# A change to a kernel

A Trainium2 kernel in Tile. Each change is traced through the code before it is run; then its result is given, and at the end why.

## The inputs

From the reference program:

~~~python
D_MODEL = 1024
BATCH = 1
SEQ = 256
DEPTH = 2
GRID_W = 64
CTX_LEN = 256
CHUNK = 64
MIX_W = D_MODEL
N_BRANCH = 3
RET_HEADS = 4
RET_DK = 256
RET_DV = MIX_W // RET_HEADS
MLSTM_HEADS = 4
MLSTM_DK = 128
MLSTM_DV = MIX_W // MLSTM_HEADS
GDN_HEADS = 8
GDN_DK = 128
GDN_DV = MIX_W // GDN_HEADS
CONV_K = 5
D_FF = 4 * D_MODEL
ROPE_BASE = 10000.0
LN_EPS = 1e-5
RMS_EPS = 1e-6
DN_ALPHA = (2 * DEPTH) ** 0.25
DN_BETA = (8 * DEPTH) ** -0.25
RET_WIDTHS = (RET_HEADS * RET_DK, RET_HEADS * RET_DK, MIX_W, MIX_W)
MLSTM_WIDTHS = (MLSTM_HEADS * MLSTM_DK, MLSTM_HEADS * MLSTM_DK, MIX_W, MIX_W, 2 * MLSTM_HEADS, 2 * MLSTM_HEADS)
GDN_QKV_W = 2 * GDN_HEADS * GDN_DK + MIX_W
GDN_WIDTHS = (GDN_QKV_W, MIX_W, 2 * GDN_HEADS, 2 * GDN_HEADS)
GATE_W = N_BRANCH * D_MODEL
GROUP_WIDTHS = (sum(RET_WIDTHS), sum(MLSTM_WIDTHS), sum(GDN_WIDTHS), GATE_W)
IN_DIM = sum(GROUP_WIDTHS)
kernel_name = 'hybrid_ret_mlstm_gdn_prefix_block'
_drawn_inputs = setup_inputs
def setup_inputs(seed: int = 0) -> dict:
    key = jax.random.key(seed)
    ks = jax.random.split(key, 24)
    f32 = jnp.float32
    def nrm(k, shape, scale):
        return jax.random.normal(k, shape, f32) * scale
    ret_h = jnp.arange(RET_HEADS, dtype=f32)
    ret_base = jnp.log(-jnp.log1p(-(2.0 ** (-5.0 - ret_h))))
    dt_init = jnp.exp(jax.random.uniform(ks[12], (DEPTH, 2, GDN_HEADS), f32, np.log(1e-3), np.log(1e-1)))
    return {
        'x': nrm(ks[0], (BATCH, SEQ, D_MODEL), 1.0),
        'c': nrm(ks[1], (BATCH, D_MODEL), 1.0),
        'ctx': nrm(ks[2], (BATCH, CTX_LEN, D_MODEL), 1.0),
        'c_ctx': nrm(ks[3], (D_MODEL,), 1.0),
        'w_ada': nrm(ks[4], (DEPTH, D_MODEL, 6 * D_MODEL), D_MODEL ** -0.5),
        'b_ada': nrm(ks[5], (DEPTH, 6 * D_MODEL), 0.02),
        'w_in': nrm(ks[6], (DEPTH, D_MODEL, IN_DIM), D_MODEL ** -0.5),
        'conv_w': nrm(ks[7], (DEPTH, CONV_K, GDN_QKV_W), CONV_K ** -0.5),
        'ret_decay': ret_base + nrm(ks[8], (DEPTH, 2, RET_HEADS), 0.05),
        'mlstm_i_bias': nrm(ks[9], (DEPTH, 2, MLSTM_HEADS), 0.1),
        'mlstm_f_bias': jnp.linspace(3.0, 6.0, MLSTM_HEADS, dtype=f32) + nrm(ks[10], (DEPTH, 2, MLSTM_HEADS), 0.1),
        'gdn_a_log': jnp.log(jax.random.uniform(ks[11], (DEPTH, 2, GDN_HEADS), f32, 1.0, 16.0)),
        'gdn_dt_bias': dt_init + jnp.log(-jnp.expm1(-dt_init)),
        'mlstm_norm_w': 1.0 + nrm(ks[13], (DEPTH, MIX_W), 0.02),
        'gdn_norm_w': 1.0 + nrm(ks[14], (DEPTH, GDN_DV), 0.02),
        'w_branch': nrm(ks[15], (DEPTH, N_BRANCH, MIX_W, D_MODEL), MIX_W ** -0.5),
        'w_out': nrm(ks[16], (DEPTH, D_MODEL, D_MODEL), D_MODEL ** -0.5 * DN_BETA),
        'ln1_g': 1.0 + nrm(ks[17], (DEPTH, D_MODEL), 0.02),
        'ln1_b': nrm(ks[18], (DEPTH, D_MODEL), 0.02),
        'w_mlp1': nrm(ks[19], (DEPTH, D_MODEL, D_FF), D_MODEL ** -0.5),
        'w_mlp2': nrm(ks[20], (DEPTH, D_FF, D_MODEL), D_FF ** -0.5 * DN_BETA),
        'ln2_g': 1.0 + nrm(ks[21], (DEPTH, D_MODEL), 0.02),
        'ln2_b': nrm(ks[22], (DEPTH, D_MODEL), 0.02),
    }
def setup_inputs(seed=0):
    import zlib
    import numpy as np
    out = dict(_drawn_inputs(seed))
    spreads = {}
    factors = {'mlstm_i_bias': 8.0, 'mlstm_norm_w': 30.277, 'gdn_norm_w': 23.047}
    for name, (base, spread) in spreads.items():
        noise = np.random.default_rng([zlib.crc32(name.encode()), seed]).standard_normal(out[name].shape)
        drawn = base * np.exp(spread * noise) if base else spread * noise
        out[name] = jnp.asarray(drawn.astype(out[name].dtype))
    for name, factor in factors.items():
        out[name] = (out[name] * factor).astype(out[name].dtype)
    return out
~~~

## The kernel

This version passes the check below. Parts that the changes do not touch are left out, as marked.

~~~python
import math
from contextlib import ExitStack, nullcontext
import numpy as np
import concourse.bass as bass
import concourse.tile as tile
from concourse import mybir
F32 = mybir.dt.float32
F32R = mybir.dt.float32r
BF16 = mybir.dt.bfloat16
AF = mybir.ActivationFunctionType
ALU = mybir.AluOpType
DEPTH = 2
D = 1024
L = 512
NT = 4
ALPHA = (2 * DEPTH) ** 0.25
LN_EPS = 1e-5
RMS_EPS = 1e-6
C_RET = 0
C_ML = 4096
C_GDN = 7184
C_GATE = 11312
NEG = -1e30
_INS = ['x', 'c', 'ctx', 'c_ctx', 'w_ada', 'b_ada', 'w_in', 'conv_w', 'ret_decay', 'mlstm_i_bias',
        'mlstm_f_bias', 'gdn_a_log', 'gdn_dt_bias', 'mlstm_norm_w', 'gdn_norm_w', 'w_branch', 'w_out',
        'ln1_g', 'ln1_b', 'w_mlp1', 'w_mlp2', 'ln2_g', 'ln2_b']
def shape_constants():
    import ml_dtypes
    f = np.float32
    k = {}
    i = np.arange(128)
    up = (i[:, None] <= i[None, :]).astype(f)
    misc = np.stack([np.eye(128, dtype=f), up, up.T.copy(), np.ones((128, 128), f)], 1)
    k['misc'] = np.ascontiguousarray(misc)
    b = np.zeros((128, 3, 128), f)
    b[:, 0] = np.eye(128)
    b[:, 1] = np.where(up > 0, 0.0, NEG)
    b[:, 2] = np.where(up.T > 0, 0.0, NEG)
    k['miscb'] = b.astype(ml_dtypes.bfloat16)
    upm, lom = up > 0, up.T > 0
    mm = np.zeros((6, 128, 128), f)
    for li, sz in enumerate((16, 32, 64)):
        blk, pair = i // sz, i // (2 * sz)
        same = blk[:, None] == blk[None, :]
        odd = (blk % 2 == 1)[:, None]
        mm[2 * li] = (pair[:, None] == pair[None, :]) & ~same
        mm[2 * li + 1] = same & np.where(odd, upm, lom)
    k['mmask'] = np.ascontiguousarray(mm.transpose(1, 0, 2)).astype(ml_dtypes.bfloat16)
    u = np.arange(384) - 128
    v = (u[None, :] - i[:, None]).astype(f)
    toep = np.stack([np.maximum(v, 0), np.maximum(-v, 0), 256 + v, 256 - v, (v == 0).astype(f)], 1)
    k['toep'] = np.ascontiguousarray(toep.astype(f))
    fr = (f(10000.0) ** (-np.arange(64, dtype=f) / f(64))).astype(f)
    il = np.arange(256)
    rope = np.zeros((128, 2, 2, 256), f)
    for ax, pos in enumerate((il // 64, il % 64)):
        ang = (pos.astype(f)[None, :] * fr[:, None]).astype(f)
        c, s = np.cos(ang).astype(f), np.sin(ang).astype(f)
        rope[:, ax, 0] = np.concatenate([c, c], 0)
        rope[:, ax, 1] = np.concatenate([s, -s], 0)
    k['rope'] = rope
    sel = np.zeros((4, 32, 4, 2), f)
    for j in range(4):
        sel[j, [0, 2, 4], j, 0] = 1
        sel[j, [1, 3, 4], j, 1] = 1
    k['sel5'] = sel.reshape(128, 8)
    rows = np.zeros((128, 24), f)
    for j in range(24):
        r = j if j < 16 else 48 + j
        rows[r, j] = rows[r + 32, j] = 1
    k['rows'] = rows
    sg = np.zeros((128, 4), f)
    sg[0:16, 0] = 1.0
    sg[32:40, 0] = -1.0
    sg[32:36, 1] = 1.0
    sg[36:40, 2] = 1.0
    sg[:, 3] = -0.5
    k['sgn'] = sg
    return k
class Net:
    def __init__(self, ctx, tc, I, out, K):
        self.tc, self.nc, self.I, self.out, self.K = tc, tc.nc, I, out, K
        self.uid = 0
        P = lambda n, **kw: ctx.enter_context(tc.tile_pool(name=n, bufs=1, **kw))
        self.sb = P("sb")
        self.ps = P("ps", space=bass.MemoryType.PSUM)
        self.dr = P("dr", space=bass.MemoryType.DRAM)
        self.consts()
    BUFS = dict(raw=3, wh=3, wl=3, ci=2, p=16, t=3, b=6, s1=5, s2=3, mg=8, v=3, my=2, vi=4,
                V=2, cR=2, cX=2, cXd=2, cS=4, sm=20)
    def T(self, tag, shape=(128, 512), dt=F32, bufs=None):
        self.uid += 1
        return self.sb.tile(list(shape), dt, name=f"{tag}_{self.uid}", tag=tag,
                            bufs=bufs or self.BUFS.get(tag, 1))
    PB = dict(mm=2, tr=2, gr=2, ch=2)
    def PS(self, tag, shape=(128, 512)):
        self.uid += 1
        return self.ps.tile(list(shape), F32, name=f"ps{tag}_{self.uid}", tag="ps" + tag, bufs=self.PB[tag])
    def act(self, out, in_, func=AF.Identity, scale=1.0, bias=0.0, accum=None):
        if accum is None:
            return self.nc.scalar.activation(out, in_, func, bias=bias, scale=scale)
        else:
            return self.nc.scalar.activation(out, in_, func, bias=bias, scale=scale, accum_out=accum)
    def tt(self, out, a, b, op=ALU.mult, eng=None):
        (eng or self.nc.vector).tensor_tensor(out, a, b, op=op)
    def ts(self, out, a, s1, s2=None, op0=ALU.mult, op1=None, eng=None):
        if op1 is None:
            (eng or self.nc.vector).tensor_scalar(out, a, s1, None, op0=op0)
        else:
            (eng or self.nc.vector).tensor_scalar(out, a, s1, s2, op0=op0, op1=op1)
    def stt(self, out, a, s, b, op0=ALU.mult, op1=ALU.add):
        self.nc.vector.scalar_tensor_tensor(out, a, s, b, op0=op0, op1=op1)
    def tp(self, out, in_, ident=None):
        self.nc.tensor.transpose(out, in_, ident if ident is not None else self.ident)
    def mm(self, out, lhsT, rhs, start=True, stop=True):
        self.nc.tensor.matmul(out, lhsT, rhs, start=start, stop=stop)
    def consts(self):
        nc, K = self.nc, self.K
        m = self.T("kmisc", (128, 4, 128))
        nc.sync.dma_start(m, K['misc'])
        self.ident, self.tri_u, self.tri_l, self.ones = (m[:, j, :] for j in range(4))
        self.sel5 = self.T("ksel", (128, 8))
        nc.sync.dma_start(self.sel5, K['sel5'])
        self.sgn = self.T("ksgn", (128, 4))
        nc.sync.dma_start(self.sgn, K['sgn'])
        self.mhalf = self.sgn[:, 3:4]
        rw = self.T("krw", (128, 24))
        nc.sync.dma_start(rw, K['rows'])
        self.rows = self.T("krows", (128, 24), F32R)
        nc.scalar.copy(self.rows, rw)
        self.tri = [self.tri_u, self.tri_l]
        self.modc = {}
        self.early = 0
    def consts2(self):
        nc, K = self.nc, self.K
        mb = self.T("kmiscb", (128, 3, 128), BF16)
        nc.sync.dma_start(mb, K['miscb'])
        self.identb = mb[:, 0, :]
        self.negm = [mb[:, 1, :], mb[:, 2, :]]
        mk = self.T("kmmask", (128, 6, 128), BF16)
        nc.sync.dma_start(mk, K['mmask'])
        self.mmask = mk
        self.aident = self.T("kaid", (128, 128))
        self.ts(self.aident, self.ident, ALPHA)
        zrow = self.T("p", (128, 512))
        nc.gpsimd.memset(zrow, 0.0)
        self.imgs = []
        for j in range(2):
            im = self.dr.tile([4, 129, 128], F32, name=f"img{j}", tag=f"img{j}", bufs=1)
            nc.sync.dma_start(im[:, 0:128, :].rearrange("u p i -> p u i"), zrow.rearrange("p (u i) -> p u i", u=4))
            self.imgs.append(im)
        self.img_n = 0
    @staticmethod
    def diag(t):
        return bass.AP(tensor=t.tensor, offset=t.offset, ap=[[2064, 32], [128, 16], [1, 16]])
    def rpow(self, out, in_, eps, n):
        self.ts(out, in_, eps, op0=ALU.add)
        e = self.mhalf
        if n > 1:
            e = e.to_broadcast([128, n]) if len(out.shape) == 2 else None
        self.tt(out, out, e, op=ALU.pow, eng=self.nc.gpsimd)
    def split(self, hi, lo, src):
        self.nc.scalar.copy(hi, src)
        self.tt(lo, src, hi.bitcast(F32), op=ALU.subtract)
    def W(self, ap, nk=8):
        n = ap.shape[1]
        raw = self.T("raw", (128, nk, n))
        self.nc.sync.dma_start(raw, ap.rearrange("(k p) n -> p k n", p=128))
        return self.wsplit(raw)
    def wsplit(self, raw):
        hi = self.T("wh", raw.shape, F32R)
        lo = self.T("wl", raw.shape, F32R)
        n = raw.shape[1] // 4 if raw.shape[1] > 2 else 1
        for j in range(raw.shape[1] // n):
            s = slice(j * n, (j + 1) * n)
            self.split(hi[:, s], lo[:, s], raw[:, s])
        return hi, lo
    def mm3(self, ps, w, xs, t0=0, n=L, clear=True):
        hi, lo = w
        xh, xl = xs
# ... lines 181 to 190 left out
    def mm3_all(self, w, xs):
        ps = self.PS("gr" if self.early == 1 else "mm")
        if self.early:
            self.early -= 1
            first = self.whole(self.mm3(ps[:, 0:256], w, xs, 0, 256))
            with self.tc.issue_after(first.ins):
                self.whole(self.mm3(ps[:, 256:], w, xs, 256, 256, clear=False))
        else:
            yield from self.mm3(ps, w, xs)
        return ps
    def projg(self, ap, xs, t0=0, t1=L):
        n = t1 - t0
        w = self.W(ap)
        if n == L:
            return (yield from self.mm3_all(w, xs))
        ps = self.PS("mm")[:, :n]
        yield from self.mm3(ps, w, xs, t0, n)
        return ps
    def proj(self, *a):
        return self.whole(self.projg(*a))
    COL = 1 / 2400
    MM = 128 * 4 * COL
    @staticmethod
    def whole(gen):
        while True:
            try:
                next(gen)
            except StopIteration as e:
                return e.value
    def start(self, gen, delay=0.0):
        th = [self.clk + delay, gen]
        self.threads.append(th)
        return th
    def pump(self):
        i = 0
        while i < len(self.threads):
            th = self.threads[i]
            i += 1
            if th[0] <= self.clk:
                r = next(th[1], None)
                i = 0
                if r is None:
                    self.threads.remove(th)
                else:
                    self.clk += r[0]
                    th[0] = self.clk + r[1]
    def stream(self, gen):
        for c in gen:
            self.clk += c[0] if isinstance(c, tuple) else c
            self.pump()
    def drain_all(self):
        while self.threads:
            self.drain(self.threads[0])
    def drain(self, th):
        while th in self.threads:
            self.clk = max(self.clk, min(x[0] for x in self.threads))
            self.pump()
    def cond(self):
        nc, I = self.nc, self.I
        cr = self.T("sc1", (16, 128))
        nc.sync.dma_start(cr[0:8, :], I['c'].rearrange("o (k p) -> (o k) p", p=128))
        nc.sync.dma_start(cr[8:16, :], I['c_ctx'].rearrange("(k p) -> k p", p=128))
        th = self.T("jk", (16, 128))
        self.act(th, cr, AF.Tanh, scale=0.5)
        self.stt(cr, th, 1.0, cr, op0=ALU.add, op1=ALU.mult)
        self.ts(cr, cr, 0.5)
        ps = self.PS("tr")[:, :16]
        self.tp(ps, cr, self.ident[:16, :16])
        cs = self.T("cs", (128, 16))
        self.nc.vector.tensor_copy(cs, ps)
        c4 = self.T("c4", (128, 8, 4), F32R)
        v = cs.rearrange("p (w k) -> p k w", w=2)
        c4v = c4.rearrange("p k (h w) -> p k h w", h=2)
        nc.scalar.copy(c4v[:, :, 0, :], v)
        self.tt(c4v[:, :, 1, :], v, c4v[:, :, 0, :].bitcast(F32), op=ALU.subtract)
        self.c4 = c4
        c2 = self.T("c2", (128, 8, 2))
        self.nc.vector.tensor_copy(c2, v)
        self.c2 = c2
    def ada(self, l, sec, half=None, exact=False, bank="mm", gap=0.0, tag="raw", after=None):
        nc, I = self.nc, self.I
        if (l, sec) not in self.modc:
# ... lines 273 to 309 left out
    def feed(self, todo, gap):
        for a in todo:
            yield from self.ada(*a, bank="gr", gap=gap)
    def stats(self, src, n, eps=LN_EPS):
        nch = (n + 511) // 512
        st = self.T("sm", (128, nch, 6))
        for j in range(nch):
            self.nc.vector.bn_stats(st[:, j, :], src[:, j * 512:min(n, (j + 1) * 512)])
        mv = self.T("sm", (128, 2))
        self.nc.vector.bn_aggr(mv, st)
        rs = self.T("sm", (128, 1))
        self.rpow(rs, mv[:, 1:2], eps, 1)
        return mv, rs
    def normed(self, src):
        mv, rs = self.stats(src, 1024)
        self.ts(src, src, mv[:, 0:1], rs, op0=ALU.subtract, op1=ALU.mult)
        return src
    def ln_begin(self, l, s_shift, s_scale):
        self.mod = self.modc[l, s_shift], self.modc[l, s_scale]
        nsh = self.T("nsh", (128, 8, 2))
        self.ts(nsh, self.mod[0], -1.0)
        self.mod += (nsh,)
        self.h = [self.T(f"hh{k}", dt=F32R) for k in range(8)], [self.T(f"hl{k}", dt=F32R) for k in range(8)]
    def ln_T(self, xn, pr):
        sh, sc, nsh = self.mod
        hh, hl = self.h
        which = 1 - pr
        c = slice(256 * pr, 256 * pr + 256)
        for k2 in range(4):
            ps = self.PS("tr").rearrange("p (k n) -> p k n", k=2)
            for kk in range(2):
                for ti in range(2):
                    k = 2 * k2 + kk
                    self.tp(ps[:, kk, ti * 128:(ti + 1) * 128], xn[2 * pr + ti][:, k * 128:(k + 1) * 128])
            for kk in range(2):
                k = 2 * k2 + kk
                s, b, nb = (t[:, k, which:which + 1] for t in (sc, sh, nsh))
                self.last_T = self.act(hh[k][:, c], ps[:, kk, :], AF.Identity, scale=s, bias=b)
                tm = self.T("s1", (128, 256))
                if kk == 0:
                    self.ts(tm, ps[:, kk, :], s, b, op0=ALU.mult, op1=ALU.add)
                    self.tt(hl[k][:, c], tm, hh[k][:, c].bitcast(F32), op=ALU.subtract, eng=self.nc.gpsimd)
                else:
                    self.act(tm, hh[k][:, c].bitcast(F32), AF.Identity, bias=nb)
                    self.stt(hl[k][:, c], ps[:, kk, :], s, tm, op0=ALU.mult, op1=ALU.subtract)
            yield 2 * self.MM, 0.3
    def post_begin(self, resid, g, b, tiles):
        nc = self.nc
        self.gbt = []
        for a in (g, b):
            t = self.T("b", (128, 1024))
            nc.sync.dma_start(t, a.partition_broadcast(128))
            self.gbt.append(t)
        self.res = {t: resid(t) for t in tiles}
        self.pn = {}
    def post_half(self, uT, t, hf, last):
        rh = self.res[t][:, hf * 512:(hf + 1) * 512]
        if not hf:
# ... lines 368 to 381 left out
        pss.append(ps)
    def post_norm(self, ts, out, last=False):
        nc = self.nc
        gt, bt = self.gbt
        sm = {t: self.T("sm", (128, 4)) for t in ts}
# ... lines 387 to 410 left out
        for t in ts:
# ... lines 412 to 414 left out
            else:
                self.tt(sm[t][:, 2:3], sm[t][:, 0:1], rs2[t])
                self.act(r, r, AF.Identity, scale=rs2[t], bias=sm[t][:, 2:3])
    def norm_seg(self, uT, pr, hf, out, last=False):
        for t in (2 * pr, 2 * pr + 1):
            self.post_half(uT, t, hf, last)
            yield (8 if last else 2) * self.MM, 0.5
        if hf:
            self.post_norm((2 * pr, 2 * pr + 1), out, last)
            if not last:
                yield 0.0, self.D_LN
                yield from self.ln_T(self.res, pr)
    def small_cols(self, l):
        nc, I = self.nc, self.I
        cw = self.T("sc1", (120, 128))
        nc.sync.dma_start(cw, I['conv_w'][l].rearrange("t (k p) -> (t k) p", p=128))
        pw = self.PS("tr")[:, :120]
        self.tp(pw, cw, self.ident[:120, :120])
        self.cw = self.T("cw", (128, 5, 24))
        self.ts(self.cw, pw.rearrange("p (t k) -> p t k", t=5), 0.5)
        nw = self.T("sc1", (9, 128))
        nc.sync.dma_start(nw[0:8, :], I['mlstm_norm_w'][l].rearrange("(k p) -> k p", p=128))
        nc.sync.dma_start(nw[8:9, :], I['gdn_norm_w'][l:l + 1, :])
        pn = self.PS("tr")[:, :9]
        self.tp(pn, nw, self.ident[:9, :9])
        self.nw = self.T("nw", (128, 9))
        self.ts(self.nw, pn, 0.5)
        lg = self.T("lg", (128, 8))
        nc.sync.dma_start(lg, I['ret_decay'][l].rearrange("d h -> (d h)").partition_broadcast(128))
        self.act(lg, lg, AF.Exp)
        self.ts(lg, lg, -1.0)
        self.lg = lg
    def small_proj(self, l):
        nc, I = self.nc, self.I
        w = I['w_in'][l]
        raw = self.T("raw", (128, 8, 128))
        nc.gpsimd.memset(raw, 0.0)
        wv = lambda c, n: w[:, c:c + n].rearrange("(k p) n -> p k n", p=128)
        nc.sync.dma_start(raw[:, :, 0:16], wv(C_GDN + 4112, 16))
        nc.sync.dma_start(raw[:, :, 32:40], wv(C_ML + 3080, 8))
        nc.sync.dma_start(raw[:, :, 64:72], wv(C_ML + 3072, 8))
        nc.sync.dma_start(raw[:, :, 96:112], wv(C_GDN + 4096, 16))
        self.clk += 8 * 1536 * self.COL
        return self.whole(self.mm3_all(self.wsplit(raw), self.h))
    def small(self, l, ps):
        nc, I = self.nc, self.I
# ... lines 461 to 471 left out
        R = lambda: self.T("p", (128, 512))
# ... lines 473 to 477 left out
        self.ts(u[q], t[q], 1.0, op0=ALU.add)
# ... lines 479 to 483 left out
        self.tt(xs[q], xs[q], t[q], op=ALU.subtract)
# ... lines 485 to 493 left out
        for w_, (rows, src) in enumerate(((slice(0, 16), xs), (slice(96, 112), bt))):
            pg = self.PS("tr")[:, :64].rearrange("p (c n) -> p c n", c=4)
            for c in range(4):
                self.tp(pg[:, c, :], src[rows, c * 128:(c + 1) * 128], self.ident[rows, rows])
            nc.vector.tensor_copy(gb[:, w_], pg)
        self.gtok, self.btok = gb[:, 0], gb[:, 1]
        yield 0.9, 0.8
        pc = self.PS("tr")[:, :128].rearrange("p (w c n) -> p w c n", w=2, c=4)
        for d in range(2):
            hs = slice(8 * d, 8 * d + 8)
            self.mm(pc[:, 0, :, hs], self.tri[d], self.gtok[:, :, hs])
        self.mm(pc[:, 1], self.ones, self.gtok)
        yield 1.3, 0.3
        rw = self.T("rw", (128, 512), F32R)
        nc.gpsimd.memset(rw.bitcast(F32), 0.0)
        z = self.T("gz", (128, 2, 4, 16))
        nc.gpsimd.memset(z, 0.0)
        pr_ = self.PS("tr")
        for d in range(2):
            hs = slice(8 * d, 8 * d + 8)
            nc.vector.tensor_copy(z[:, d, :, hs], self.gtok[:, :, hs])
        for c in range(4):
            for d in range(2):
                self.mm(pr_[0:16, c * 128:(c + 1) * 128], z[:, d, c, :], self.tri[d], start=(d == 0), stop=(d == 1))
        yield 8 * self.MM, 0.3
        nc.scalar.copy(rw[0:16], pr_[0:16])
        self.tt(rw[32:48], pr_[0:16], rw[0:16].bitcast(F32), op=ALU.subtract)
        self.rw = rw
        gs = self.T("gs", (128, 5, 4, 16))
        self.ngc, self.negc, self.egc, self.egl, self.edl = (gs[:, j] for j in range(5))
        self.ts(self.ngc, pc[:, 0], -1.0)
        self.act(self.egc, pc[:, 0], AF.Exp)
        self.act(self.egl, pc[:, 1], AF.Exp)
        self.tt(self.edl, pc[:, 1], self.ngc, op=ALU.add)
        self.act(self.edl, self.edl, AF.Exp)
        self.ts(self.negc, self.egc, -1.0)
        lf = xs
# ... lines 531 to 536 left out
        s1, s2 = self.sgn[m, 1:2], self.sgn[m, 2:3]
# ... lines 538 to 540 left out
        self.tt(a[m], ir[m], Bf[m], op=ALU.subtract)
# ... lines 542 to 547 left out
        self.tt(Bf[m], Bf[m], Mf[m], op=ALU.add)
        self.act(Bf[m], Bf[m], AF.Exp, scale=-1.0)
        yield 0.0, self.D_SM[1]
        pa = self.PS("tr")[:, :64].rearrange("p (w c n) -> p w c n", w=2, c=4)
        for c in range(4):
            self.tp(pa[:, 0, c, :], a[m, c * 128:(c + 1) * 128], self.ident[m, 32:40])
            self.tp(pa[:, 1, c, :], Bf[m, c * 128:(c + 1) * 128], self.ident[m, 32:40])
        ae = self.T("ae", (128, 2, 4, 8))
        nc.vector.tensor_copy(ae, pa)
        self.atok, self.emm = ae[:, 0], ae[:, 1]
        m2 = slice(64, 72)
        self.ts(u[m2], Mf[m], -1.0)
        nc.scalar.copy(rw[m2], u[m2])
        self.tt(rw[96:104], u[m2], rw[m2].bitcast(F32), op=ALU.subtract)
        yield 0.9, 0.0
    def row(self, j):
        return self.rows[:, j:j + 1].to_broadcast([128, 128])
    def gdn_proj(self, l, h, S):
        nc = self.nc
        w = self.I['w_in'][l]
        for j, nm in ((1, "k"), (2, "v"), (0, "q")):
            c0 = C_GDN + j * 1024 + h * 128
            t0 = 256 if (l == 1 and nm == "q") else 0
            sg = range(1 if t0 else 0, 2)
            ps = yield from self.projg(w[:, c0:c0 + 128], self.h, t0)
            ci = self.T("ci", (128, 2, 260))
            s0 = sg[0]
            ns = len(sg)
            nc.gpsimd.memset(ci[:, :, 0:2], 0.0)
            nc.gpsimd.memset(ci[:, :, 258:260], 0.0)
            nc.scalar.copy(ci[:, s0:, 2:258], ps.rearrange("p (s n) -> p s n", s=ns))
            o = self.T("p")
            ov = o.rearrange("p (s n) -> p s n", s=2)[:, s0:, :]
            tl = j * 8 + h
            cw = lambda tap: self.cw[:, tap, tl:tl + 1]
            self.act(ov, ci[:, s0:, 0:256], AF.Copy, scale=cw(0))
            for tap in range(1, 5):
                self.stt(ov, ci[:, s0:, tap:tap + 256], cw(tap), ov)
            th = self.T("s1")[:, t0:]
            self.act(th, o[:, t0:], AF.Tanh)
            self.stt(o[:, t0:], th, 1.0, o[:, t0:], op0=ALU.add, op1=ALU.mult)
            S[nm] = o
        S["g"] = yield from self.silu2(w[:, C_GDN + 3072 + h * 128:C_GDN + 3072 + (h + 1) * 128], S["q"])
    def gtile(self, q=None):
        if self.t0 and q is not None:
            return q[:, 0:self.t0]
        return self.T("p")[:, self.t0:]
    def silu2(self, ap, q):
        ps = yield from self.projg(ap, self.h, self.t0)
        g = self.gtile(q)
        self.act(g, ps, AF.Tanh, scale=0.5)
        self.stt(g, g, 1.0, ps, op0=ALU.add, op1=ALU.mult)
        return g
    def gdn_mid(self, l, h, S):
        nc = self.nc
        kc = list(range(4))
        qc = kc if l == 0 else [2, 3]
        q0 = qc[0]
        cs = lambda c: slice(c * 128, (c + 1) * 128)
        ss = self.T("ss", (128, 2, 4), bufs=2)
        if l == 1:
            nc.gpsimd.memset(ss, 1.0)
        jk = self.T("jk", (128, 128), bufs=1)
        psk = self.PS("tr").rearrange("p (c n) -> p c n", c=4)
        for c in kc:
            self.tp(psk[:, c, :], S["k"][:, cs(c)])
        kt = self.T("mg", (128, 4, 128))
        nc.scalar.copy(kt, psk)
        for c in kc:
            self.act(jk, kt[:, c, :], AF.Square, accum=ss[:, 0, c:c + 1])
        yield 2 * self.MM, 1.0
        psq = self.PS("tr").rearrange("p (c n) -> p c n", c=4)
        for c in qc:
# ... lines 621 to 625 left out
        self.ts(ss, ss, RMS_EPS, op0=ALU.add)
# ... lines 627 to 642 left out
        yield 2 * self.MM, 1.0
        kk = self.PS("gr").rearrange("p (c n) -> p c n", c=4)
        qk = self.PS("gr").rearrange("p (c n) -> p c n", c=4)
        for c in kc:
            self.mm(kk[:, c, :], S["k"][:, cs(c)], S["k"][:, cs(c)])
            if c in qc:
                self.mm(qk[:, c, :], S["k"][:, cs(c)], S["q"][:, cs(c)])
        yield 8 * self.MM, 0.5
        N = self.T("mg", (128, 4, 128))
        at = self.T("b", (128, 8, 128))
        des = []
        for d in range(2):
            rb = self.PS("ch").rearrange("p (c n) -> p c n", c=4)
            self.mm(rb, self.identb, self.negm[d].unsqueeze(1).to_broadcast([128, 4, 128]), start=True, stop=False)
            self.mm(rb, self.row(8 * d + h), self.rw.rearrange("p (c n) -> p c n", c=4), start=False)
            de = self.T("s2", (128, 4, 128))
            des.append(de)
            for c in kc:
                self.act(de[:, c, :], rb[:, c, :], AF.Exp, bias=self.ngc[:, c, 8 * d + h:8 * d + h + 1])
            self.tt(at[:, 4 * d + q0:4 * d + 4, :], qk[:, q0:, :], de[:, q0:, :])
            for c in kc:
                if d == 0:
                    self.act(de[:, c, :], de[:, c, :], AF.Copy, scale=bs[:, 0, 0, c:c + 1])
                else:
                    self.stt(de[:, c, :], de[:, c, :], bs[:, 0, 1, c:c + 1], des[0][:, c, :])
            yield 2 * self.MM, 1.5
        self.tt(N, kk, de)
        S.update(kt=kt, vt=vt, N=N, at=at, rs=rs, bs=bs)
    def gdn_inv(self, l, h, S):
        nc = self.nc
        nd = self.dr.tile([4, 129, 128], F32, name=f"nd{l}_{h}", tag="nd", bufs=2)
        nc.sync.dma_start(nd[:, 0:128, :].rearrange("u p i -> p u i"), S["N"])
        tr = lambda t: t.rearrange("p a b -> p b a")
        B = lambda n=64: self.T("vi", (n, 16, 16))
        U, a, Y, tm = B(), B(), B(), B()
        nc.sync.dma_start(U[0:32], self.diag(nd))
        nc.sync.dma_start(a[32:64], self.diag(nd))
        eng = nc.vector
        eng.tensor_copy(U[32:64], tr(a[32:64]))
        nc.gpsimd.memset(Y, 0.0)
        nc.gpsimd.memset(bass.AP(tensor=Y.tensor, offset=Y.offset, ap=[list(Y.ap[0]), [17, 16]]), 1.0)
        for s in range(15, 0, -1):
            n = 16 - s
            tv = tm[:, 0:s, 0:n]
            eng.tensor_tensor(tv, U[:, 0:s, s:s + 1].to_broadcast([64, s, n]),
                              Y[:, s:s + 1, s:16].to_broadcast([64, s, n]), op=ALU.mult)
            eng.tensor_tensor(Y[:, 0:s, s:16], Y[:, 0:s, s:16], tv, op=ALU.subtract)
        X = B(32)
        eng.tensor_copy(X, tr(Y[32:64]))
        eng.tensor_tensor(X, X, Y[0:32], op=ALU.add)
        nc.gpsimd.memset(bass.AP(tensor=X.tensor, offset=X.offset, ap=[list(X.ap[0]), [17, 16]]), 1.0)
        im = self.imgs[self.img_n % 2]
        self.img_n += 1
        nc.sync.dma_start(self.diag(im), X)
        S["M"] = self.T("my", (128, 4, 128))
        nc.sync.dma_start(S["M"], im[:, 0:128, :].rearrange("u p i -> p u i"))
        yield 0.0, self.delays["INV"]
    def gdn_merge(self, l, h, S):
        N, M = S["N"], S["M"]
        V = lambda: self.T("v", (128, 4, 128))
        bc = lambda m: m.unsqueeze(1).to_broadcast([128, 4, 128])
        ps = lambda: self.PS("tr").rearrange("p (c n) -> p c n", c=4)
        for lv in range(3):
            Q, Z, Y = V(), V(), V()
# ... lines 707 to 734 left out
    def gdn_chain(self, l, h, S):
        nc = self.nc
        cs = lambda c: slice(c * 128, (c + 1) * 128)
# ... lines 738 to 743 left out
        for step in range(4):
            ds = [(d, order[d][step]) for d in range(2)]
            PX = lambda: self.PS("ch").rearrange("p (w d n) -> p w d n", w=2, d=2)
# ... lines 747 to 802 left out
    def gdn_out(self, l, h, S):
        nc = self.nc
        t0 = self.t0
# ... lines 806 to 809 left out
        jk = self.T("jk", (128, 128), bufs=1)
# ... lines 811 to 815 left out
        s2 = self.T("sv2", (128, 4), bufs=2)
# ... lines 817 to 827 left out
        yield 2 * self.MM, 0.0
    def gate_out(self, b, k, ps, g, add1=False):
        t0 = self.t0
        yf = self.T("s2")
        if add1:
            self.stt(yf[:, t0:], g, 1.0, ps[:, t0:], op0=ALU.add, op1=ALU.mult)
        else:
            self.tt(yf[:, t0:], ps[:, t0:], g)
        self.nc.sync.dma_start(self.yd[b, k][:, t0:], yf[:, t0:])
    def load_y(self, b):
        t0 = self.t0
# ... lines 839 to 855 left out
    def copy_proj(self, ap, t0=0, scale=None):
        ps = yield from self.projg(ap, self.h, t0)
        o = self.T("p")
        if scale is None:
            self.nc.scalar.copy(o[:, t0:], ps)
        else:
            self.act(o[:, t0:], ps, AF.Copy, scale=scale)
        return o
# ... lines 864 to 876 left out
    def vtok(self, ap, ones=False):
        V = self.T("V", (128, 4, 257 if ones else 256))
# ... lines 879 to 882 left out
        for hf in range(2):
            ps = self.PS("mm").rearrange("p (c n) -> p c n", c=2)
            for ci in range(2):
                c = slice((2 * hf + ci) * 128, (2 * hf + ci + 1) * 128)
                for k in range(8):
                    hi, lo = (w[:, k % 4, :] for w in ws[k // 4])
                    self.mm(ps[:, ci, :], xh[k][:, c], hi, start=(k == 0), stop=False)
                    self.mm(ps[:, ci, :], xh[k][:, c], lo, start=False, stop=False)
                    self.mm(ps[:, ci, :], xl[k][:, c], hi, start=False, stop=(k == 7))
                    yield 768 * self.COL
            self.nc.scalar.copy(V[:, 2 * hf:2 * hf + 2, 0:256], ps)
        return V
    def ml_scan(self, l, h, S):
        nc = self.nc
        t0 = self.t0
        V = S["V"]
        q, k = S["q"], S["k"]
        cs = lambda c: slice(c * 128, (c + 1) * 128)
        ST = []
        for j in range(4):
            i0 = t0 if j < 2 else 256
            ps = self.PS("tr")
            self.mm(ps[:, i0:], k[:, cs(j)], q[:, i0:])
            if j < 3:
                s = self.T("t", (128, 512))
            o_ = i0 if j < 2 else 256 * (j - 2)
            nc.scalar.copy(s[:, o_:o_ + 512 - i0], ps[:, i0:])
            ST.append((s, o_ - i0))
            yield (512 - i0) * 4 * self.COL, 0.3
        o = S["o"] = self.T("b", (128, 4, 256))
        for d in range(2):
            dh = 4 * d + h
            nm = self.PS("ch")
            self.mm(nm[:, t0:], self.row(16 + dh), self.rw[:, t0:])
            yield 0.2, 0.3
            for seg in range(t0 // 256, 2):
                a, b = 2 * seg, 2 * seg + 1
                first, second = (a, b) if d == 0 else (b, a)
                js = [(0, [a, b]), (1, [a, b])] if seg else []
                js += [(first, [a, b]), (second, [second])]
                O = [self.PS("gr") for _ in range(2)]
                for n_, (j, it) in enumerate(js):
                    if j // 2 == seg:
                        nc.tensor.matmul(nm[:, cs(j)], self.identb, self.negm[d], start=False, stop=True,
                                         skip_group_check=True)
                    r = slice(it[0] * 128, it[-1] * 128 + 128)
                    n = r.stop - r.start
                    E = self.T("s2", (128, 256))[:, :n]
                    W = self.T("s2", (128, 256))[:, :n]
                    self.act(E, nm[:, r], AF.Exp, bias=self.atok[:, j, dh:dh + 1])
                    s, o_ = ST[j]
                    self.tt(W, E, s[:, r.start + o_:r.stop + o_])
                    yield 0.1, self.delays["E"]
                    for x, i in enumerate(it):
                        self.mm(O[i - a][:, 0:257], W[:, x * 128:(x + 1) * 128], V[:, j, :],
                                start=(n_ == 0), stop=(n_ == len(js) - (2 if i == first else 1)))
                    yield len(it) * 257 * 4 * self.COL, 0.0
                r = self.T("mr", (128, 2), bufs=2)
                for x in range(2):
                    self.act(r[:, x:x + 1], O[x][:, 256:257], AF.Abs)
                self.tt(r, r, self.emm[:, a:a + 2, dh], op=ALU.max)
                nc.vector.reciprocal(r, r)
                for x in range(2):
# ... lines 946 to 948 left out
                    else:
                        self.stt(dst, src, r[:, x:x + 1], dst)
    def head_ln(self, o, it):
        st = self.T("hst", (128, 4, 6), bufs=2)
        mv = self.T("hmv", (128, 4, 2), bufs=2)
        for i in it:
            self.nc.vector.bn_stats(st[:, i, :], o[:, i, :])
            self.nc.vector.bn_aggr(mv[:, i, :], st[:, i, :])
        rs = self.T("hrs", (128, 4), bufs=2)
        q = slice(it[0], 4)
        self.ts(rs[:, q], mv[:, q, 1], LN_EPS, op0=ALU.add)
        self.tt(rs[:, q], rs[:, q], self.mhalf.to_broadcast([128, len(it)]), op=ALU.pow, eng=self.nc.gpsimd)
        for i in it:
            self.ts(o[:, i, :], o[:, i, :], mv[:, i, 0:1], rs[:, i:i + 1], op0=ALU.subtract, op1=ALU.mult)
    def head_T(self, b, h, o, g, it, add1):
        for j in range(2):
            ps = self.PS("tr")
            for i in it:
                self.tp(ps[:, i * 128:(i + 1) * 128], o[:, i, j * 128:(j + 1) * 128])
            k = 2 * h + j
            self.gate_out(b, k, ps, g[j], add1)
    def ml_out(self, l, h, S):
        it = list(range(self.t0 // 128, 4))
        self.head_ln(S["o"], it)
        yield 0.0, self.delays["OUT"]
        self.head_T(1, h, S["o"], S["g"], it, True)
        yield 4 * self.MM, 0.0
    def rope(self, ps, ax, o, t0, scale):
        rp = self.ropet
        if t0 == 0:
            self.act(o[:, 0:256], ps[:, 0:256], AF.Copy, scale=scale)
        x = ps[:, 256 - t0:512 - t0]
        tm = self.T("s1", (128, 256))
        self.stt(tm[0:64], x[64:128], scale, rp[64:128, ax, 1, :], op0=ALU.mult, op1=ALU.mult)
        self.stt(tm[64:128], x[0:64], scale, rp[0:64, ax, 1, :], op0=ALU.mult, op1=ALU.mult)
        self.stt(o[:, 256:], x, scale, rp[:, ax, 0, :], op0=ALU.mult, op1=ALU.mult)
        self.tt(o[:, 256:], o[:, 256:], tm, op=ALU.add)
    def ret_begin(self, l):
        nc = self.nc
        rp = self.T("b", (128, 2, 2, 256))
        nc.sync.dma_start(rp, self.K['rope'])
        self.ropet = rp
    def ret_proj(self, l, h, S):
        w = self.I['w_in'][l]
        for nm, base, t0, sc in (("q", 0, self.t0, 1.0), ("k", 1024, 0, 1.0 / 16)):
# ... lines 994 to 1005 left out
    def ret_scan(self, l, h, S):
        nc = self.nc
        t0 = self.t0
        it = list(range(t0 // 128, 4))
        cs = lambda c: slice(c * 128, (c + 1) * 128)
        lf, lb = self.lg[:, h:h + 1], self.lg[:, 4 + h:5 + h]
        ds = self.T("b", (128, 2, 384))
        def tab(j):
            t = self.T("s2", (128, 384))
            nc.sync.dma_start(t, self.K['toep'][:, j, :])
            return t
# ... lines 1017 to 1024 left out
        V = S["V"]
        O = [self.PS("gr").rearrange("p (c n) -> p c n", c=2) if a >= it[0] // 2 else None for a in range(2)]
        for j in range(4):
# ... lines 1028 to 1032 left out
            W = self.T("s2", (128, 512))
# ... lines 1034 to 1051 left out
    def ret_out(self, l, h, S):
        it = list(range(self.t0 // 128, 4))
        self.head_ln(S["o"], it)
        yield 0.0, self.delays["OUT"]
        self.head_T(0, h, S["o"], S["g"], it, False)
        yield 4 * self.MM, 0.0
    def mtile(self, f, tag):
        if not self.t0:
            return self.T(tag)
        if f % 2 == 0:
            self.mpair = self.T(tag)
        return self.mpair[:, 256 * (f % 2):256 * (f % 2) + 256]
    def branch(self, l, order, b):
        t0 = self.t0
        n = L - t0
        def gate(f):
            c0 = C_GATE + b * 1024 + f * 128
            ps = yield from self.projg(self.I['w_in'][l][:, c0:c0 + 128], self.h, t0)
            t = self.T("s1")
            self.act(t[:, t0:], ps, AF.Tanh, scale=0.5)
            return t
# ... lines 1073 to 1090 left out
    @staticmethod
    def seg(mc, f, a):
        w = 1 - a // 256
        return mc[:, f, w:w + 1]
    def out_proj(self, l, done):
        t0 = self.t0
# ... lines 1097 to 1114 left out
        t0 = self.t0
# ... lines 1116 to 1147 left out
    def run(self):
        nc, I = self.nc, self.I
        def load(t):
            r = self.T("b", (128, 1024))
            src = I['ctx'][0] if t < 2 else I['x'][0]
            nc.sync.dma_start(r, src[(t % 2) * 128:(t % 2 + 1) * 128, :])
            return r
# ... lines 1155 to 1162 left out
        xd = [self.dr.tile([512, 1024], F32, name=f"xd{j}", tag=f"xd{j}", bufs=1) for j in range(2 * DEPTH - 1)]
        def spilled(j):
            def f(t):
                r = self.T("b", (128, 1024))
                nc.sync.dma_start(r, xd[j][t * 128:(t + 1) * 128, :])
                return r
            return f
# ... lines 1170 to 1173 left out
        for l in range(DEPTH):
# ... lines 1175 to 1182 left out
            self.yd = {(b, k): self.dr.tile([128, 512], F32, name=f"yd{l}_{b}_{k}", tag=f"yd{b}_{k}", bufs=1)
# ... lines 1184 to 1188 left out
            self.drain_all()
            self.early = 0 if last else 3
            for a in self.FX[2 * l]:
                self.whole(self.ada(*a, exact=True, bank="ch", after=self.last_T))
            if not last:
                self.small_cols(l + 1)
                feed = self.start(self.feed(self.FEED, self.GAP[1]))
            def begin():
                if not last:
                    self.drain(feed)
                    self.ln_begin(l + 1, 0, 1)
                self.post_begin(spilled(2 * l), I['ln2_g'][l], I['ln2_b'][l], tiles)
            def done(pr, hf, acc):
                self.start(self.norm_seg(acc, pr, hf, self.out[0] if last else xd[2 * l + 1], last), 0.5)
            self.stream(self.mlp(l, begin, done))
            self.drain_all()
            for a in self.FX[2 * l + 1]:
                self.whole(self.ada(*a, exact=True, bank="ch", after=self.last_T))
    FEED = [(0,5,0),(1,0),(1,1),(1,2,0),(1,3),(1,4)]
    FX = [(0,5,1)],[(1,2,1)],[(1,5)],[]
    XL = ((),(0,1),(2,3),())
    XE = (1,1,1,1)
    ITEMS = ('grgrgrgrgmgmgmgm', 'grgrgrgrgmgmgmgm')
    BORDER = ((0, 2, 1), (0, 2, 1))
    def mixers(self, l, sm):
# ... lines 1214 to 1217 left out
        proj = {"g": self.gdn_proj, "m": self.ml_proj, "r": self.ret_proj}
        def item(ty, it, S):
            for f, wait in stages[ty]:
                if wait:
                    yield 0.0, wait
                yield from f(l, it, S)
        cnt = {"g": 0, "r": 0, "m": 0}
        live = []
        for ty in self.ITEMS[l]:
# ... lines 1227 to 1230 left out
            S = {}
# ... lines 1232 to 1247 left out
    DELAYS = [dict(zip("INV Z W1 MY R X S OUT E W".split(), d)) for d in ((30,1.1,1.1,1.1,.7,.8,.7,6,1.3,1.0),)*2]
    D_LN = 6
    D_SM = (8,6)
    GAP = (8,4.5)
    LIVE = 2
def build(nc, tc, I, out, K):
    with ExitStack() as ctx:
        Net(ctx, tc, I, out, K).run()
def kernel(**inputs):
# ... lines 1257 to 1259 left out
    arrays, I, K = {}, {}, {}
    for name in _INS:
        a = np.ascontiguousarray(inputs[name])
        arrays[f"in_{name}_dram"] = a
        I[name] = nc.dram_tensor(f"in_{name}_dram", a.shape, mybir.dt.from_np(a.dtype), kind="ExternalInput").ap()
    for name, a in shape_constants().items():
        arrays[f"const_{name}_dram"] = a
        K[name] = nc.dram_tensor(f"const_{name}_dram", a.shape, mybir.dt.from_np(a.dtype), kind="ExternalInput").ap()
    out = nc.dram_tensor("out_0_dram", (1, 256, 1024), F32, kind="ExternalOutput").ap()
# ... lines 1269 to 1273 left out
~~~

## The check

Each version is built for the chip and then run in the instruction-level simulator with its race detector on. The run must end, and the outputs must be finite and agree with the reference within bounds. A version can fail by a data race, a semaphore race, a deadlock, NaN or inf, wrong values, a read of memory that it has not written, or a refusal by the build. The simulator fills memory that was never written with NaN and refuses most reads of bytes that still belong to an earlier tile. Tile gives a tile its slot at its first write; tiles of one tag take their slots in the order in which the code first writes them, while other ready work may be reordered; a deadlock over slots is found when the kernel is built.

## Change 1, to the kernel above

~~~diff
--- before.py
+++ after.py
@@ -32,11 +32,9 @@
     up = (i[:, None] <= i[None, :]).astype(f)
     misc = np.stack([np.eye(128, dtype=f), up, up.T.copy(), np.ones((128, 128), f)], 1)
     k['misc'] = np.ascontiguousarray(misc)
-    b = np.zeros((128, 3, 128), f)
-    b[:, 0] = np.eye(128)
-    b[:, 1] = np.where(up > 0, 0.0, NEG)
-    b[:, 2] = np.where(up.T > 0, 0.0, NEG)
-    k['miscb'] = b.astype(ml_dtypes.bfloat16)
+    neg = [np.where(t > 0, 0.0, NEG).astype(f) for t in (up, up.T)]
+    k['negm'] = np.ascontiguousarray(np.stack(neg, 1)).astype(ml_dtypes.bfloat16)
+    k['gmask'] = np.ascontiguousarray(np.stack([np.tile(m, (1, 4)) for m in neg], 0))
     upm, lom = up > 0, up.T > 0
     mm = np.zeros((6, 128, 128), f)
     for li, sz in enumerate((16, 32, 64)):
@@ -64,11 +62,6 @@
         sel[j, [0, 2, 4], j, 0] = 1
         sel[j, [1, 3, 4], j, 1] = 1
     k['sel5'] = sel.reshape(128, 8)
-    rows = np.zeros((128, 24), f)
-    for j in range(24):
-        r = j if j < 16 else 48 + j
-        rows[r, j] = rows[r + 32, j] = 1
-    k['rows'] = rows
     sg = np.zeros((128, 4), f)
     sg[0:16, 0] = 1.0
     sg[32:40, 0] = -1.0
@@ -87,7 +80,7 @@
         self.dr = P("dr", space=bass.MemoryType.DRAM)
         self.consts()
     BUFS = dict(raw=3, wh=3, wl=3, ci=2, p=16, t=3, b=6, s1=5, s2=3, mg=8, v=3, my=2, vi=4,
-                V=2, cR=2, cX=2, cXd=2, cS=4, sm=20)
+                V=2, cR=2, cX=2, cXd=2, cS=4, sm=18, rb=2)
     def T(self, tag, shape=(128, 512), dt=F32, bufs=None):
         self.uid += 1
         return self.sb.tile(list(shape), dt, name=f"{tag}_{self.uid}", tag=tag,
@@ -124,24 +117,17 @@
         self.sgn = self.T("ksgn", (128, 4))
         nc.sync.dma_start(self.sgn, K['sgn'])
         self.mhalf = self.sgn[:, 3:4]
-        rw = self.T("krw", (128, 24))
-        nc.sync.dma_start(rw, K['rows'])
-        self.rows = self.T("krows", (128, 24), F32R)
-        nc.scalar.copy(self.rows, rw)
         self.tri = [self.tri_u, self.tri_l]
         self.modc = {}
         self.early = 0
     def consts2(self):
         nc, K = self.nc, self.K
-        mb = self.T("kmiscb", (128, 3, 128), BF16)
-        nc.sync.dma_start(mb, K['miscb'])
-        self.identb = mb[:, 0, :]
-        self.negm = [mb[:, 1, :], mb[:, 2, :]]
+        mb = self.T("kmiscb", (128, 2, 128), BF16)
+        nc.sync.dma_start(mb, K['negm'])
+        self.negm = [mb[:, 0, :], mb[:, 1, :]]
         mk = self.T("kmmask", (128, 6, 128), BF16)
         nc.sync.dma_start(mk, K['mmask'])
         self.mmask = mk
-        self.aident = self.T("kaid", (128, 128))
-        self.ts(self.aident, self.ident, ALPHA)
         zrow = self.T("p", (128, 512))
         nc.gpsimd.memset(zrow, 0.0)
         self.imgs = []
@@ -247,7 +233,7 @@
             self.pump()
     def cond(self):
         nc, I = self.nc, self.I
-        cr = self.T("sc1", (16, 128))
+        cr = self.T("cR", (16, 128))
         nc.sync.dma_start(cr[0:8, :], I['c'].rearrange("o (k p) -> (o k) p", p=128))
         nc.sync.dma_start(cr[8:16, :], I['c_ctx'].rearrange("(k p) -> k p", p=128))
         th = self.T("jk", (16, 128))
@@ -426,13 +412,13 @@
                 yield from self.ln_T(self.res, pr)
     def small_cols(self, l):
         nc, I = self.nc, self.I
-        cw = self.T("sc1", (120, 128))
+        cw = self.T("jk", (120, 128))
         nc.sync.dma_start(cw, I['conv_w'][l].rearrange("t (k p) -> (t k) p", p=128))
         pw = self.PS("tr")[:, :120]
         self.tp(pw, cw, self.ident[:120, :120])
         self.cw = self.T("cw", (128, 5, 24))
         self.ts(self.cw, pw.rearrange("p (t k) -> p t k", t=5), 0.5)
-        nw = self.T("sc1", (9, 128))
+        nw = self.T("jk", (9, 128))
         nc.sync.dma_start(nw[0:8, :], I['mlstm_norm_w'][l].rearrange("(k p) -> k p", p=128))
         nc.sync.dma_start(nw[8:9, :], I['gdn_norm_w'][l:l + 1, :])
         pn = self.PS("tr")[:, :9]
@@ -504,9 +490,9 @@
             self.mm(pc[:, 0, :, hs], self.tri[d], self.gtok[:, :, hs])
         self.mm(pc[:, 1], self.ones, self.gtok)
         yield 1.3, 0.3
-        rw = self.T("rw", (128, 512), F32R)
-        nc.gpsimd.memset(rw.bitcast(F32), 0.0)
-        z = self.T("gz", (128, 2, 4, 16))
+        self.grow = self.dr.tile([16, 512], F32, name=f"grow{l}", tag=f"grow{l}", bufs=1)
+        self.mrow = self.dr.tile([8, 512], F32, name=f"mrow{l}", tag=f"mrow{l}", bufs=1)
+        z = self.T("cX", (128, 2, 4, 16))
         nc.gpsimd.memset(z, 0.0)
         pr_ = self.PS("tr")
         for d in range(2):
@@ -516,9 +502,9 @@
             for d in range(2):
                 self.mm(pr_[0:16, c * 128:(c + 1) * 128], z[:, d, c, :], self.tri[d], start=(d == 0), stop=(d == 1))
         yield 8 * self.MM, 0.3
-        nc.scalar.copy(rw[0:16], pr_[0:16])
-        self.tt(rw[32:48], pr_[0:16], rw[0:16].bitcast(F32), op=ALU.subtract)
-        self.rw = rw
+        gr = R()
+        nc.scalar.copy(gr[0:16], pr_[0:16])
+        nc.sync.dma_start(self.grow, gr[0:16])
         gs = self.T("gs", (128, 5, 4, 16))
         self.ngc, self.negc, self.egc, self.egl, self.edl = (gs[:, j] for j in range(5))
         self.ts(self.ngc, pc[:, 0], -1.0)
@@ -557,11 +543,16 @@
         self.atok, self.emm = ae[:, 0], ae[:, 1]
         m2 = slice(64, 72)
         self.ts(u[m2], Mf[m], -1.0)
-        nc.scalar.copy(rw[m2], u[m2])
-        self.tt(rw[96:104], u[m2], rw[m2].bitcast(F32), op=ALU.subtract)
+        nc.sync.dma_start(self.mrow, u[m2])
         yield 0.9, 0.0
-    def row(self, j):
-        return self.rows[:, j:j + 1].to_broadcast([128, 128])
+    def spread(self, row, mask=None):
+        t = self.T("p" if mask is None else "rb")
+        if mask is None:
+            self.nc.sync.dma_start(t, row.partition_broadcast(128))
+        else:
+            self.nc.sync.dma_start(t, mask)
+            self.nc.gpsimd.dma_start(t, row.partition_broadcast(128), accum_op=ALU.add)
+        return t
     def gdn_proj(self, l, h, S):
         nc = self.nc
         w = self.I['w_in'][l]
@@ -604,6 +595,7 @@
         qc = kc if l == 0 else [2, 3]
         q0 = qc[0]
         cs = lambda c: slice(c * 128, (c + 1) * 128)
+        rbs = [self.spread(self.grow[8 * d + h, :], self.K['gmask'][d]) for d in range(2)]
         ss = self.T("ss", (128, 2, 4), bufs=2)
         if l == 1:
             nc.gpsimd.memset(ss, 1.0)
@@ -652,10 +644,8 @@
         at = self.T("b", (128, 8, 128))
         des = []
         for d in range(2):
-            rb = self.PS("ch").rearrange("p (c n) -> p c n", c=4)
-            self.mm(rb, self.identb, self.negm[d].unsqueeze(1).to_broadcast([128, 4, 128]), start=True, stop=False)
-            self.mm(rb, self.row(8 * d + h), self.rw.rearrange("p (c n) -> p c n", c=4), start=False)
-            de = self.T("s2", (128, 4, 128))
+            rb = rbs[d].rearrange("p (c n) -> p c n", c=4)
+            de = rb
             des.append(de)
             for c in kc:
                 self.act(de[:, c, :], rb[:, c, :], AF.Exp, bias=self.ngc[:, c, 8 * d + h:8 * d + h + 1])
@@ -665,7 +655,7 @@
                     self.act(de[:, c, :], de[:, c, :], AF.Copy, scale=bs[:, 0, 0, c:c + 1])
                 else:
                     self.stt(de[:, c, :], de[:, c, :], bs[:, 0, 1, c:c + 1], des[0][:, c, :])
-            yield 2 * self.MM, 1.5
+            yield 0.0, 1.5
         self.tt(N, kk, de)
         S.update(kt=kt, vt=vt, N=N, at=at, rs=rs, bs=bs)
     def gdn_inv(self, l, h, S):
@@ -898,6 +888,7 @@
         V = S["V"]
         q, k = S["q"], S["k"]
         cs = lambda c: slice(c * 128, (c + 1) * 128)
+        nm = self.spread(self.mrow[h, :])
         ST = []
         for j in range(4):
             i0 = t0 if j < 2 else 256
@@ -912,9 +903,9 @@
         o = S["o"] = self.T("b", (128, 4, 256))
         for d in range(2):
             dh = 4 * d + h
-            nm = self.PS("ch")
-            self.mm(nm[:, t0:], self.row(16 + dh), self.rw[:, t0:])
-            yield 0.2, 0.3
+            if d:
+                nm = self.spread(self.mrow[4 + h, :])
+                yield 0.0, 5.0
             for seg in range(t0 // 256, 2):
                 a, b = 2 * seg, 2 * seg + 1
                 first, second = (a, b) if d == 0 else (b, a)
@@ -922,14 +913,21 @@
                 js += [(first, [a, b]), (second, [second])]
                 O = [self.PS("gr") for _ in range(2)]
                 for n_, (j, it) in enumerate(js):
-                    if j // 2 == seg:
-                        nc.tensor.matmul(nm[:, cs(j)], self.identb, self.negm[d], start=False, stop=True,
-                                         skip_group_check=True)
                     r = slice(it[0] * 128, it[-1] * 128 + 128)
                     n = r.stop - r.start
                     E = self.T("s2", (128, 256))[:, :n]
                     W = self.T("s2", (128, 256))[:, :n]
-                    self.act(E, nm[:, r], AF.Exp, bias=self.atok[:, j, dh:dh + 1])
+                    at_ = self.atok[:, j, dh:dh + 1]
+                    if j // 2 == seg:
+                        for x, i in enumerate(it):
+                            Ex = E[:, x * 128:(x + 1) * 128]
+                            if i == j:
+                                self.tt(Ex, nm[:, cs(i)], self.negm[d], op=ALU.add)
+                                self.act(Ex, Ex, AF.Exp, bias=at_)
+                            else:
+                                self.act(Ex, nm[:, cs(i)], AF.Exp, bias=at_)
+                    else:
+                        self.act(E, nm[:, r], AF.Exp, bias=at_)
                     s, o_ = ST[j]
                     self.tt(W, E, s[:, r.start + o_:r.stop + o_])
                     yield 0.1, self.delays["E"]
@@ -1194,7 +1192,10 @@
                 self.small_cols(l + 1)
                 feed = self.start(self.feed(self.FEED, self.GAP[1]))
             def begin():
-                if not last:
+                if last:
+                    self.aident = self.T("cR", (128, 128))
+                    self.ts(self.aident, self.ident, ALPHA)
+                else:
                     self.drain(feed)
                     self.ln_begin(l + 1, 0, 1)
                 self.post_begin(spilled(2 * l), I['ln2_g'][l], I['ln2_b'][l], tiles)
~~~

### Trace

1. The hunks in order.
- Constants: `miscb` gives way to `negm` (128,2,128) bf16 and `gmask` (2,128,512) fp32; `rows` goes.
- `BUFS`: `sm` 20 to 18, new tag `rb=2`.
- `consts`, `consts2`: `krw`, `krows`, `identb` and the early `aident` go; `kmiscb` shrinks to two planes.
- `cond`: `cr` moves from `sc1` to `cR`. `small_cols`: `cw` and `nw` move from `sc1` to `jk`.
- `small`: tile `rw` is replaced by DRAM tiles `grow{l}` [16,512] and `mrow{l}` [8,512]; `z` moves to `cX`; a new `gr` of tag `p`.
- `row` becomes `spread`, a broadcast DMA, with an accumulating DMA when masked.
- `gdn_mid`: `rbs` replaces the PSUM `ch` bank and the two matmuls; `de` is `rb` itself.
- `ml_scan`: `nm` becomes an SBUF tile of tag `p`; the diagonal mask is a vector add.
- `run`: `aident` is built in `begin()` in tag `cR`, for the last layer only.

2. Are the masks the same values in the same orientation? The old matmul with `identb` gave `negm[d]` itself, 0 where `up > 0` for d=0. The new `neg` list is over `(up, up.T)`. `np.tile(m, (1, 4))` gives (128,512), the mask repeated for four chunks, and `K['gmask'][d]` is (128,512), the shape of the `rb` tile. `np.stack(neg, 1)` is (128,2,128), matching `kmiscb`. The values agree.

3. Does the space still fit? Added per partition: `rb`, 2 × 2048 = 4096 bytes. Removed: `krw` 96, `krows` 96, one bf16 plane 256, `kaid` 512, `sc1` 512, `rw` 2048, `gz` 512, together 4032. Each `sm` slot holds at least (2,6) fp32, 48 bytes, so two slots return 96 or more. 4128 against 4096: no growth, provided `cR` and `cX` already hold 512 bytes; their main allocations are left out, but their names in `gdn_chain` belong beside (d, n) = (2,128) data. PSUM only loses uses.

4. Who writes `grow` before its read? `gr = R()`, `nc.scalar.copy(gr[0:16], pr_[0:16])`, then `dma_start(self.grow, gr[0:16])`: all 16 rows, all 512 columns. Row 8d+h is the old pair `rw[j] + rw[j+32]`, high plus low part, now plain fp32. Each layer makes its own tile, so layer 1 does not overwrite layer 0. The DMA into DRAM and the later broadcast share a tile and are therefore tracked.
The read now stands at the top of `gdn_mid` rather than after its yields. Could it be issued before the write? `gdn_proj` comes first with three `projg` and one `silu2`; at layer 0 the last two are each about 8·3·512/2400 = 5.1 µs of pump time, some 10 µs. The printed `small` yields before the write include 0.9+0.8, 1.3+0.3 and 8·MM+0.3, beside hidden ones. Where `mixers` waits for `sm` is left out, so this stays a small risk rather than a finding.

5. The accumulating DMA: `sync.dma_start(t, mask)` followed by `gpsimd.dma_start(t, ..., accum_op=ALU.add)`. The Trainium skill's DMA page allows accumulation only from GpSimd, which is the queue used, and warns that an accumulate beside another access to the same bytes loses writes unless the earlier semaphore is awaited. Both DMAs write the same tile `t`, so Tile places that wait; `act(de, rb)` is likewise a reader of it. Each destination element is named once; the repeated side is the DRAM source, which that page permits. Both sides are fp32, so no cast arises. Sum: -1e30 plus a finite row, finite.

6. Does in-place `de = rb` lose anything? For each c, `act(de[:, c], rb[:, c], Exp, bias)` is element-by-element on itself. `at` multiplies `qk` by `de` before the scaling, as before. At d=1, `stt` adds `des[0]`, which is `rbs[0]`, still live because this `stt` is itself a later reader of it; `rbs[1]` has the other slot. `N = kk * de` is the last reader. The next g item finds two slots released there; its masks wait for that, and nothing printed in the older item's remainder needs the newer one's `rb`. No cycle follows.

7. `mrow`: `ts(u[m2], Mf[m], -1.0)` then a DMA of `u[64:72]`, 8 rows. The old row 16+dh selected 64+dh plus 96+dh, so `mrow[dh]` with dh = h and 4+h is the same row. `nm` for d=0 is written before the first use; for d=1 it is rebound ahead of the seg loop. An integer-indexed row is a 1-D access, the form `post_begin` broadcasts.

8. The diagonal mask, by hand. d=0, seg=0: js = (0,[0,1]), (1,[1]). j=0: i=0 masked, i=1 plain. j=1: i=1 masked. The old code masked `cs(0)` before trip one and `cs(1)` before trip two: equal. d=1, seg=1: js = (0,[2,3]), (1,[2,3]), (3,[2,3]), (2,[2]). For j=0 and 1, `j // 2` is 0, so the whole-range `act` runs unmasked. j=3: i=2 plain, i=3 masked; j=2: i=2 masked. Equal again. Both `Ex` pieces cover all n columns before `tt(W, E, ...)`, so no unwritten byte is read. The add takes fp32 and bf16 inputs from SBUF, both from partition 0; the vector engine computes in fp32 internally, and the start quadrants agree.

9. Does tag `p`, still 16, run dry? Printed or implied holdings: g item 4 (k, v, q, g); m about 4, plus one `nm`, briefly two; r about 6 by its 256-wide heads. With three items overlapping, for example, m+g+m gives 4+2+4+4 = 14, and r+g+m gives 14 while that m has no `nm` yet. `gr` in `small` lives only until its DMA. The exact counts sit in left-out lines, so this is a residual doubt about deadlock, with no cycle shown.

10. Reused tags. `jk` has one slot: `cw` is read by one transpose, then `nw` takes the slot; nothing reads `cw` later (`self.cw` is a separate tile). `cr` in `cR` dies after its transpose in `cond`. `z` in `cX` is fully memset before the partial copies, and ends with the `pr_` matmuls.

11. `aident`: the reader is not printed; `post_half(uT, t, hf, last)` and the cost `8 if last else 2` point to the last norm alone. `begin()` writes it before `post_begin`, and the last gdn chain, another family of `cR`, precedes the MLP. A printed reader without `last` does not exist.

12. `sm` at 18: `stats` takes three, four input tiles need 12; `post_norm` handles two tiles, with part left out. Each set ends with its own normalisation, so 18 leaves room in what is printed.

13. Weighing: no certain fault was met. The riskiest new access is the accumulating broadcast into `rb`, closed by both DMAs naming the one tile `t`. Left over are slot pressure on `p` and `sm` and the earlier read of `grow`, each possible only through unseen lines. The forecast is that the version passes.

Verdict before the run: it passes the check (chance of passing: 80 in 100).

### Result

The version passed the check. It also gave the right result on a Trainium2 chip.

## Why change 1 passed

A near version deadlocked:

~~~text
DeadlockException: Deadlock detected!
Tile t_61_236 (needed by I-237, InstMemset from kernel.py::265) is waiting for a slot of tag 't' of pool 'sb' (bufs=3); all of that tag's slots are held by t_11_86, t_30_143, t_50_201.
Tile ci_152_726 (needed by I-727, InstMemset from kernel.py::567) is waiting for a slot of tag 'ci' of pool 'sb' (bufs=2); all of that tag's slots are held by ci_131_573, ci_138_647.
Tile prow_2882_16020 (needed by I-16021, InstMemset from kernel.py::448) is waiting for a slot of tag 'prow' of pool 'sb' (bufs=1); all of that tag's slots are held by prow_145_679.
[cut]
~~~

From that version to this one:

~~~diff
--- before.py
+++ after.py
@@ -234,5 +234,5 @@
     def cond(self):
         nc, I = self.nc, self.I
-        cr = self.T("jk", (16, 128))
+        cr = self.T("cR", (16, 128))
         nc.sync.dma_start(cr[0:8, :], I['c'].rearrange("o (k p) -> (o k) p", p=128))
         nc.sync.dma_start(cr[8:16, :], I['c_ctx'].rearrange("(k p) -> k p", p=128))
~~~

The easiest break is in `cond`, where the change gives `cr` a new tag. `th = self.T("jk", (16, 128))` takes the only `jk` slot: `jk` is absent from `BUFS`, so `T` gives one. `cr` must outlive the first write of `th`, because `self.stt(cr, th, 1.0, cr, ...)` reads both, and the `ts` and transpose follow. With `cr = self.T("cR", (16, 128))`, which has two slots, both tiles live together.

The near version had `cr` in `jk`. `self.act(th, cr, AF.Tanh, scale=0.5)` then waits for the slot that `cr` holds, while the release of `cr` waits for the `stt` that needs `th`. The rule that a tag's slots are shared and freed only after all accessors is the language's own; the printed part of the message states slot waits of other tags.

The printed lines of that message do not name `jk`; they name `t`, `ci` and `prow`, and the rest is cut. These are likely work backed up behind `cond`, which produces `c4` and `c2`. The differing line is this one, which pins the pair.

In `small_cols`, `jk` is safe: `cw` is finished at its transpose before `nw` is needed. The accumulating broadcast in `spread` is ordered, since both DMAs write the one tile `t`.

The trace in hindsight. The forecast was right. Step 10 came nearest: it follows `cr` in `cR` to its transpose and `cw` and `nw` through `jk`, but does not set `cr` against `th`, which holds `jk` in `cond` at the same time. Steps 2, 5, 6 and 8 close the mask values, the accumulation, the in-place `de` and the diagonal masks by printed lines. Steps 4, 9, 11 and 12 rested partly on left-out lines: the order of `grow`'s write and read, pressure on `p`, the reader of `aident`, and `sm` at 18. The pass settles these for this build; the slot counts of 14 in step 9 remain estimates.

To carry over. When a tile is moved to another tag, list the tiles of that tag first written while it still has a later reader; with one slot, a later tile that the earlier one's last reader needs deadlocks the build.
